# A change to a kernel

A Trainium2 kernel in raw Bass. Each change is traced through the code before it is run; then its result is given, and at the end why.

## The inputs

From the reference program:

~~~python
D_MODEL = 1024
BATCH = 1
SEQ = 512
DEPTH = 2
GRID_W = 64
CTX_LEN = 256
EPS = 1e-6
NEG = -1e30
Q_BLOCK = 128
ROPE_DIM = 64
ROPE_THETA = 10000.0
A_HEADS = 8
A_KV_HEADS = 2
A_HEAD_DIM = ROPE_DIM
A_WINDOW = 128
B_HEADS = 4
B_HEAD_DIM = ROPE_DIM
C_HEADS = 4
C_Q_RANK = 256
C_KV_RANK = 128
C_NOPE_DIM = 128
C_ROPE_DIM = ROPE_DIM
C_V_DIM = 128
D_HEADS = 8
D_HEAD_DIM = 64
D_WIN_ROWS = 8
D_WIN_COLS = 16
MIX_EVEN = A_HEADS * A_HEAD_DIM + B_HEADS * 2 * B_HEAD_DIM
MIX_ODD = C_HEADS * C_V_DIM + D_HEADS * D_HEAD_DIM
EVEN_SPLITS = (A_HEADS * A_HEAD_DIM, A_KV_HEADS * A_HEAD_DIM, A_KV_HEADS * A_HEAD_DIM, B_HEADS * 2 * B_HEAD_DIM, B_HEADS * 2 * B_HEAD_DIM, B_HEADS * 2 * B_HEAD_DIM, MIX_EVEN)
ODD_SPLITS = (C_Q_RANK, C_KV_RANK, C_ROPE_DIM, D_HEADS * D_HEAD_DIM, D_HEADS * D_HEAD_DIM, D_HEADS * D_HEAD_DIM, MIX_ODD)
IN_EVEN = sum(EVEN_SPLITS)
IN_ODD = sum(ODD_SPLITS)
HEAD_DIM = 64
LRU_WIDTH = 512
LRU_BLOCKS = 8
LRU_BLOCK = LRU_WIDTH // LRU_BLOCKS
def setup_inputs(seed=0):
    out = dict(first_inputs(seed))
    for name, value in second_inputs(seed + 1).items():
        if name != "x":
            out[name + "_2"] = value
    return out
def setup_inputs(seed=0):
    import zlib
    import numpy as np
    out = dict(_drawn_inputs(seed))
    spreads = {}
    factors = {'ev_norm_g': 6.452,
     'ev_b_ada': 2.707,
     'ev_a_sink': 8.0,
     'ev_b_lambda': 8.0,
     'ev_b_subln_g': 7.434,
     'od_norm_g': 8.0,
     'od_b_ada': 4.064,
     'od_c_q_norm_g': 8.0,
     'od_c_kv_norm_g': 8.0,
     'od_d_rpb': 8.0,
     'l0_norm_mix_2': 3.319,
     'l0_norm_ffn_2': 4.245,
     'l0_mod_b_2': 3.597,
     'l0_conv_b_2': 8.0,
     'l0_lru_ba_2': 8.0,
     'l0_lru_bx_2': 8.0,
     'l0_cmp_pe_k_2': 8.0,
     'l0_cmp_w1_k_2': 4.308,
     'l0_cmp_w2_k_2': 4.307,
     'l1_norm_mix_2': 5.349,
     'l1_norm_ffn_2': 4.345,
     'l1_mod_b_2': 5.687}
    for name, (base, spread) in spreads.items():
        noise = np.random.default_rng([zlib.crc32(name.encode()), seed]).standard_normal(out[name].shape)
        drawn = base * np.exp(spread * noise) if base else spread * noise
        out[name] = jnp.asarray(drawn.astype(out[name].dtype))
    for name, factor in factors.items():
        out[name] = (out[name] * factor).astype(out[name].dtype)
    return out
~~~

## The kernel

This version passes the check below. Parts that the changes do not touch are left out, as marked.

~~~python
from contextlib import ExitStack
import numpy as np
import concourse.bass as bass
from concourse import mybir
F32 = mybir.dt.float32
F32R = mybir.dt.float32r
ALU = mybir.AluOpType
ACT = mybir.ActivationFunctionType
AXX = mybir.AxisListType.X
NEG = -1e30
LOW = -3e38
EPS = 1e-6
LAM_INIT = 0.2
NRING = 4
NADA = 2
NEARLY = 15
# ... lines 17 to 23 stand in the diff
    at = 0
    for name, n in (("c", 8), ("cc", 8), ("c2", 8), ("ev_g", 8), ("od_g", 8), ("l0m_g", 8), ("l0f_g", 8),
                    ("l1m_g", 8), ("l1f_g", 8), ("subln", 1), ("cq_g", 2), ("ckv_g", 1), ("conv_w", 16),
                    ("conv_b", 4), ("ba", 4), ("bx", 4), ("lam", 4), ("ev_b", 16),
# ... lines 28 to 32 left out
C_ID, C_ONE, C_COS, C_SIN, C_MA, C_CMP, C_DM, C_ROT, C_VALID = 0, 128, 256, 768, 1280, 1920, 2044, 2108, 2236
# ... lines 34 to 39 left out
class Stream:
# ... lines 41 to 44 left out
    def wait_ge(self, signal, event):
        if self.eng is None:
            return
        value = event if isinstance(event, int) else signal.at[event]
        if self.met.get(id(signal), 0) < value:
            self.met[id(signal)] = value
            self.eng.wait_ge(signal.sem, value)
    def then_inc(self, signal, event=None, by=1):
        signal.n += by
        if event is not None:
            signal.at[event] = signal.n
        if self.eng is not None:
            self.last.then_inc(signal.sem, by)
        return signal.n
    def matmul(self, out, lhsT, rhs, start, stop):
        if self.eng is not None:
            self.last = self.eng.matmul(out, lhsT, rhs, start=start, stop=stop, skip_group_check=True)
        return self
# ... lines 63 to 66 left out
    def activation(self, out, in_, func, bias=0.0, scale=1.0, accum=None):
        if self.eng is not None and accum is None:
            self.last = self.eng.activation(out, in_, func, bias=bias, scale=scale)
        elif self.eng is not None:
            self.last = self.eng.activation(out, in_, func, bias=bias, scale=scale, accum_out=accum)
        return self
    def tensor_tensor(self, out, a, b, op):
        if self.eng is not None:
            self.last = self.eng.tensor_tensor(out, a, b, op)
        return self
# ... lines 77 to 86 left out
    def tensor_copy(self, out, a):
        if self.eng is not None:
            self.last = self.eng.tensor_copy(out, a)
        return self
# ... lines 91 to 98 left out
    def tensor_reduce(self, out, a, axis, op, negate=False):
        if self.eng is not None and negate:
            self.last = self.eng.tensor_reduce(out, a, axis, op, negate=True)
        elif self.eng is not None:
            self.last = self.eng.tensor_reduce(out, a, axis, op)
        return self
# ... lines 105 to 120 left out
    def dma_start(self, out, in_):
        if self.eng is not None:
            self.last = self.eng.dma_start(out, in_)
        return self
# ... lines 125 to 129 left out
def _ring_plan():
    plan = []
# ... lines 132 to 139 stand in the diff
                         ("l1_wd", 12, 2048)):
        for j in EV_ORDER if name == "ev_in" else range(nch):
            plan.append((name, j, n))
    return plan
PLAN = _ring_plan()
FIRST = {}
for _i, (_name, _j, _n) in enumerate(PLAN):
    FIRST.setdefault(_name, _i)
# ... lines 148 to 154 stand in the diff
    if PLAN[_i][0] == "l1_ki":
        SPLIT_BEFORE[_i] = None
# ... lines 157 to 164 stand in the diff
SECOND = {"l0m": FIRST["l0_in1"] + 1, "l0f": FIRST["l0_gu"] + 1, "l1m": FIRST["l1_qi"] + 1, "l1f": FIRST["l1_gu"] + 1}
STAGES = {"ev": ("ev_ada", 0, ("c", "cc"), "ev_g"), "od": ("od_ada", 0, ("c", "cc"), "od_g"),
# ... lines 167 to 171 left out
    loads, steps, after = [], [], {}
# ... lines 173 to 216 left out
def program(nc, A, out_d):
    ctx = ExitStack()
    with ctx:
        def sb(name, n):
            return ctx.enter_context(nc.sbuf_tensor(name, [128, n], F32))
        def signal(name):
            return Signal(ctx.enter_context(nc.semaphore(name)))
# ... lines 224 to 232 left out
        WK, WKr = sb2("WK", 7680)
        ACC = sb("ACC", 1024)
        GATE, GATEr = sb2("GATE", 2048)
        CN = sb("CN", NCONST)
        VC = sb("VC", NVEC)
        SM = sb("SM", 344)
        EXQ, EXQr = sb2("EXQ", 960)
        PS = ctx.enter_context(nc.psum_tensor("PS", [128, 4096], F32))
        pe_product, pe_turned, pe_scores, pe_flipped, pe_attended = (
            signal(n) for n in ("pe_product", "pe_turned", "pe_scores", "pe_flipped", "pe_attended"))
        act_value, act_exp = signal("act_value"), signal("act_exp")
        dve_value, dve_mod, dve_max, dve_probs = (
            signal(n) for n in ("dve_value", "dve_mod", "dve_max", "dve_probs"))
        pool_value = signal("pool_value")
        of_pe = (pe_product, pe_turned, pe_scores, pe_flipped, pe_attended)
# ... lines 248 to 255 stand in the diff
        bias_in = [signal("bias_in0"), signal("bias_in1")]
# ... lines 257 to 263 stand in the diff
            for s in signals:
                s.at["end", stage] = s.n
        def since(e, stage):
            for s in (*of_pe, *of_act, *of_dve, *of_pool):
                e.wait_ge(s, ("end", stage))
        sm_at = [0]
        def small(n):
# ... lines 271 to 274 left out
        def vec(name, i=0, n=1):
            a, m = VEC[name]
            assert i + n <= m
            return VC[:, a + i:a + i + n]
        ident = CN[:, C_ID:C_ID + 128]
        ones = CN[:, C_ONE:C_ONE + 128]
# ... lines 281 to 304 left out
        l_e, l_s, l_q, l_p, m2sp, hba, hbx = (small(4) for _ in range(7))
# ... lines 306 to 316 left out
        def Hh(st, k, a=0, b=512):
            s = 768 if wide(st) else 512
            return Hr[:, k * s + a:k * s + b]
        def Hl(st, k, a=0, b=512, h=Hr, x=Xr, g=GBr, e=EXQr):
            if wide(st):
                return g[:, 10752 + k * 768 + a:10752 + k * 768 + b] if k < 7 else e[:, a:b]
            if k < 4:
                return h[:, 4096 + k * 512 + a:4096 + k * 512 + b]
            return x[:, 2048 + k * 512 + a:2048 + k * 512 + b]
# ... lines 326 to 331 left out
        def bank(i, a=0, b=512):
            return PS[:, i * 512 + a:i * 512 + b]
# ... lines 334 to 339 left out
        def ada_landed(i):
            return early_in[i] if i < NEARLY else ada_in[i % NADA]
        def ring_view(i, k):
            s, n = i % NRING, PLAN[i][2]
# ... lines 344 to 354 stand in the diff
            elif name == "l1_ki":
                place = GBr[:, 15360:15904] if h else EXQr[:, 0:544]
            elif name[3:] in ("gu", "wd"):
                place = GBr[:, 11264 + s * 2048 + h * 1024:12288 + s * 2048 + h * 1024]
            elif s == 0:
                return GBr[:, 0:6144].rearrange("p (k n) -> p k n", k=8)[:, h * k:h * k + k, 512:512 + n]
            elif name[:2] == "l1":
                place = WKr[:, 4608 + h * 1024:5632 + h * 1024]
            else:
                place = WKr[:, 4096:5120] if h == 0 else GBr[:, 15104:16128]
            return place[:, 0:k * n].rearrange("p (k n) -> p k n", k=k)
        def split_views(i):
            n, k, s = PLAN[i][2], 2 if PLAN[i][0][3:] == "wd" else 4, i % NRING
            out = []
            for h in range(1 if PLAN[i][0][3:] == "wd" and PLAN[i][1] % 6 == 5 else 2):
                z = slice(s * 2048 + h * n // 2, s * 2048 + (h + 1) * n // 2)
                w, lo = (R[:, z].rearrange("p (k n) -> p k n", k=k) for R in (RING, RINGr))
                out.append((w, hi_place(i, h, k, n // (2 * k)), lo))
            return out
        def split_weights(i, k):
            v = split_views(i)
            kh = k // 2
            return (lambda r, c: v[r // kh][1][:, r % kh, c]), (lambda r, c: v[r // kh][2][:, r % kh, c])
# ... lines 378 to 380 left out
        def rest_signal(i):
            return pool_value if rest_on_pool(i) else dve_value
# ... lines 383 to 491 left out
        def units_n():
            units = []
            for t in range(4):
                ob = 6 + t % 2
                for n in range(4):
# ... lines 497 to 500 left out
                    units.append(dict(
# ... lines 502 to 504 left out
                        scale=0.125, pv=pv, ob=ob, first=True, last=True, done=(4 + t, 0, 512) if n == 3 else None))
            return seated(units, "N")
        axp = lambda t, a, b: Bg(t * 516 + a, t * 516 + b)
        xc = lambda t: Bg(2064 + t * 512, 2064 + (t + 1) * 512)
        q0 = lambda t, a, b: Bg(4112 + t * 512 + a, 4112 + t * 512 + b)
        ks = lambda s, a, b: Bg(6160 + s * 512 + a, 6160 + s * 512 + b)
        v0 = 7184
# ... lines 512 to 518 stand in the diff
            for t in range(4):
# ... lines 520 to 617 left out
        def dest(tag, t, s0, n):
# ... lines 619 to 625 stand in the diff
                at, w = {"va": (va, 128), "vm": (vm, 512), "v0": (v0, 256)}[tag]
# ... lines 627 to 631 left out
            if tag in ("ga", "gm", "ag"):
# ... lines 633 to 640 stand in the diff
        def product(tag, t, s0, n):
            return bank(where["p", tag, t, s0], 0, n)
        def tensor(pe):
# ... lines 644 to 646 left out
            def next_bank(event, by):
                turn["at"] += 1
                b = turn["set"][turn["at"] % len(turn["set"])]
                take_bank(b, by)
                where[event] = b
                return b
# ... lines 653 to 656 left out
            def ada(n):
                for _ in range(n):
                    if cur.i == len(ADA_STEPS) or not ada_step():
                        break
# ... lines 661 to 711 left out
            def chunk_done(i):
                pe_product.at["chunk", i] = pe_product.n
            def fm_split(st, i, m, tag, t, by, segs=LOC, then=None):
                Wh, Wl = split_weights(i, 8)
                c = slice(m * 128, (m + 1) * 128)
                for gi, (s0, n) in enumerate(segs):
                    b = next_bank(("p", tag, t, s0), by(s0))
                    for k in range(8):
                        pe.wait_ge(rest_signal(i), ("rest", i, k // 4))
# ... lines 721 to 728 left out
            def fm_first(st, parts):
                for i, m, tag, t, by in parts:
                    next_bank(("p", tag, t, 0), by(0))
                for k in range(8):
                    pe.wait_ge(act_value, ("hh", st, k, 0))
                    for i, m, tag, t, by in parts:
                        (Wh, Wl), b, c = split_weights(i, 8), where["p", tag, t, 0], slice(m * 128, (m + 1) * 128)
                        pe.wait_ge(rest_signal(i), ("rest", i, k // 4))
                        pe.matmul(bank(b), Wh(k, c), Hh(st, k), k == 0, False)
                        pe.matmul(bank(b), Wl(k, c), Hh(st, k), False, False)
                for i, m, tag, t, by in parts:
                    Wh, b, c = split_weights(i, 8)[0], where["p", tag, t, 0], slice(m * 128, (m + 1) * 128)
# ... lines 741 to 744 left out
            def tm_split(st, i, c0, ncol, tag, by, tiles=range(4)):
                Wh, Wl = split_weights(i, 8)
# ... lines 747 to 757 left out
            def fm(i, ks_, m, tag, t, by, segs, src, ready, then=None):
                W = ring_view(i, ks_)
# ... lines 760 to 769 left out
            def tm(i, ks_, c0, ncol, tag, by, tiles, src, ready):
                W = ring_view(i, ks_)
# ... lines 772 to 792 left out
            def scores(tag, u, U):
                nh = len(U["heads"])
                for h in range(nh):
                    for d in range(U["nb"]):
                        by = (dve_max, ("masked", tag, u, h)) if U["masks"][h] is not None else (act_exp, ("exp", tag, u, h))
# ... lines 798 to 822 left out
            def products(tag, u, U):
                blocks, by = U["pv"], {}
# ... lines 825 to 1181 left out
            for t in range(2, 4):
                fm_split("l0m", FIRST["l0_in1"] + 1, t - 2, "ag", t, gated("ag", t))
            chunk_done(FIRST["l0_in1"] + 1)
            for j in range(2):
                i = FIRST["l0_in1"] + 2 + j
                for m in range(2):
# ... lines 1188 to 1236 stand in the diff
                for j in range(2):
                    pe.wait_ge(dve_value, ("hz", j))
                for g in range(2):
                    pe.matmul(bank(b1, 0, 31)[64 * g:64 * g + 64, :], W2[:, 0:64], hid2[0][:, g * 31:g * 31 + 31], True,
                              True)
# ... lines 1242 to 1259 stand in the diff
                for t in range(4):
                    pe.matmul(bank(b, t * 24, t * 24 + 24), gates_t[:, t * 128:(t + 1) * 128], ident[0:24, 0:24], True,
                              True)
# ... lines 1263 to 1282 stand in the diff
                for t in V0_AT.get(i, ()):
                    tm_split("l0m", FIRST["l0_in4"] + 1, 0, 256, "v0", lambda t: copied("v0", t, 0), (t,))
                    if t == 3:
                        chunk_done(FIRST["l0_in4"] + 1)
# ... lines 1287 to 1365 left out
        def scalar(act):
            cur = Cursor()
            def ada(n):
                for _ in range(n):
                    if cur.i == len(ADA_STEPS) or not ada_step():
                        break
# ... lines 1372 to 1390 left out
            def round_chunk(i):
                if i in split or not _is_split(i):
                    return
                split.add(i)
                act.wait_ge(ring_in[i % NRING], ("ring", i))
                if SPLIT_BEFORE[i] is not None:
                    act.wait_ge(pe_product, ("chunk", SPLIT_BEFORE[i]))
                for h, (w, hi, lo) in enumerate(split_views(i)):
                    act.activation(hi, w, ACT.Copy).then_inc(act_value, ("round", i, h))
# ... lines 1400 to 1416 left out
            def copy_out(tag, t, s0, n):
                if on_act(tag, t, s0):
                    act.wait_ge(pe_product, ("p", tag, t, s0))
                    act.activation(dest(tag, t, s0, n), product(tag, t, s0, n), ACT.Copy, scale=scaled(tag))
                    act.then_inc(act_value, ("e", tag, t, s0))
            def rope(tag, t, segs):
# ... lines 1423 to 1427 left out
                act.activation(WK[:, r % 2 * 1024:r % 2 * 1024 + 512], product(tag, t, 0, 512), ACT.Copy,
                               scale=scaled(tag))
# ... lines 1430 to 1437 left out
            def exps(tag, u, U, hs):
                nk, sm = U["nk"], sms[u % 4]
                for h in hs:
# ... lines 1441 to 1449 left out
                    act.activation(P_at(u, h, 0, nk), src, ACT.Exp, bias=nm,
                                   scale=-1.0 if negated(tag, U) else U["scale"], accum=su)
# ... lines 1452 to 1705 left out
                norm_tile("l0m", t, dve_value, ("x", "fin1", t))
# ... lines 1707 to 1715 left out
            for t in range(4):
                if t % 2 == 0:
                    round_chunk(FIRST["l0_in1"] + t // 2)
                    round_chunk(FIRST["l0_in1"] + t // 2 + 1)
                tmp = WK[:, t % 2 * 512:t % 2 * 512 + 512]
                act.wait_ge(pe_product, ("p", "ag", t, 0))
                if t > 1:
                    act.wait_ge(dve_value, ("e", "ag", t - 2, 0))
# ... lines 1724 to 1753 stand in the diff
                    act_value, ("lru", t, 0))
                act.wait_ge(pe_product, ("lru", t, 1))
                act.activation(w, bank(where["lru", t, 1]), ACT.Tanh, bias=hbx[:, t:t + 1], scale=0.5).then_inc(
                    act_value, ("lru", t, 1))
                act.wait_ge(dve_value, "m2sp")
                act.wait_ge(act_value, k)
                act.activation(u, u, ACT.Tanh, bias=m2sp[:, t:t + 1], scale=m2sp[:, t:t + 1]).then_inc(
# ... lines 1761 to 1779 stand in the diff
            def values_s(i):
# ... lines 1781 to 1847 left out
        def vector(dve):
            cur = Cursor()
            def own(k):
                dve.wait_ge(dve_value, k)
            def ada(n):
                for _ in range(n):
                    if cur.i == len(ADA_STEPS) or not ada_step():
                        break
# ... lines 1856 to 1871 left out
            def ada_chunk(st, grp, kind, cds, rows, j, kh, i):
                wv = ada_place(i).rearrange("p (k n) -> p k n", k=4)
                dve.wait_ge(ada_landed(i), ("ada_in", i))
                for k in range(4):
                    for n, cd in enumerate(cds):
                        a = ACC[:, rows[n] * 512 + j * 256:rows[n] * 512 + (j + 1) * 256]
                        if kh == 0 and k == 0:
                            if kind == 2:
                                dve.wait_ge(bias_in[rows[n]], ("bias", st, grp, rows[n]))
# ... lines 1881 to 1904 left out
            def rest(i):
                if i in split or not _is_split(i) or rest_on_pool(i):
                    return
                split.add(i)
                for h, (w, hi, lo) in enumerate(split_views(i)):
                    dve.wait_ge(act_value, ("round", i, h))
                    dve.tensor_tensor(lo, w, hi, ALU.subtract).then_inc(dve_value, ("rest", i, h))
# ... lines 1912 to 1941 left out
            def copy_out(tag, t, s0, n):
                if not on_act(tag, t, s0):
                    dve.wait_ge(pe_product, ("p", tag, t, s0))
                    if scaled(tag) == 1.0:
                        dve.tensor_copy(dest(tag, t, s0, n), product(tag, t, s0, n))
                    else:
                        dve.tensor_scalar(dest(tag, t, s0, n), product(tag, t, s0, n), scaled(tag), None, ALU.mult)
                    dve.then_inc(dve_value, ("e", tag, t, s0))
# ... lines 1950 to 1984 left out
                            dve.tensor_tensor_reduce(P_at(u, h, a0, a1), S[:, a0:a1], mask, -U["scale"], init, ALU.add,
                                                     ALU.min, nm)
# ... lines 1987 to 1993 left out
                        k = dve.tensor_scalar(nm, m, -U["scale"], None, ALU.mult).then_inc(dve_max)
# ... lines 1995 to 2180 left out
            dve.tensor_scalar(lamn, lamn, -LAM_INIT, None, ALU.add).then_inc(dve_value, "lam")
# ... lines 2182 to 2237 left out
                norm_tile("od", t)
# ... lines 2239 to 2323 left out
                norm_tile("l0m", t)
# ... lines 2325 to 2346 left out
            for t in range(4):
# ... lines 2348 to 2353 left out
                own(dve.tensor_scalar(xc(t), axp(t, 0, 512), vec("conv_w", t * 4), vec("conv_b", t), ALU.mult,
                                      ALU.add).then_inc(dve_value))
# ... lines 2356 to 2367 stand in the diff
                own(dve.tensor_scalar(l_s, l_e, 2.0, None, ALU.add).then_inc(dve_value))
                own(dve.reciprocal(l_s, l_s).then_inc(dve_value))
                own(dve.tensor_tensor(l_s, l_s, l_e, ALU.mult).then_inc(dve_value))
# ... lines 2371 to 2376 left out
                own(dve.tensor_scalar(l_q, lam, -1.0, 0.0, ALU.mult, ALU.max).then_inc(dve_value))
                own(dve.scalar_tensor_tensor(l_q, l_p, 2.0, l_q, ALU.mult, ALU.add).then_inc(dve_value))
# ... lines 2379 to 2400 stand in the diff
                own(dve.tensor_scalar(g, g, 0.044715, 1.0, ALU.mult, ALU.add).then_inc(dve_value))
                dve.tensor_tensor(g, g, z, ALU.mult).then_inc(dve_value, ("hid g", j))
# ... lines 2403 to 2411 stand in the diff
                f0 = f0s[t]
                dve.wait_ge(act_value, ("lru u", t))
                own(dve.tensor_scalar(rr, u, -1.0, 1.0, ALU.mult, ALU.add).then_inc(dve_value))
                c = dve.reciprocal(rr, rr).then_inc(dve_value)
                dve.wait_ge(act_value, ("lru", t, 1))
                own(dve.scalar_tensor_tensor(w, w, 1.0, xc(t), ALU.add, ALU.mult).then_inc(dve_value))
                f1 = dve.tensor_scalar(f0, w[:, 0:1], 0.5, None, ALU.mult).then_inc(dve_value)
                dve.wait_ge(act_value, ("lru sq", t))
# ... lines 2420 to 2424 left out
                dve.tensor_copy(w[:, 0:1], f0).then_inc(dve_value)
                own(dve.scalar_tensor_tensor(u, u, 1.0, rr, ALU.add, ALU.mult).then_inc(dve_value))
# ... lines 2427 to 2448 stand in the diff
                for t in V0_AT.get(i - 1, ()):
# ... lines 2450 to 2452 left out
            close(of_dve, "att S")
# ... lines 2454 to 2489 left out
            dve.tensor_copy(Bg(wi + 8, wi + 32), bank(where["wi turned"], 0, 24)).then_inc(dve_value, "wi")
# ... lines 2491 to 2521 left out
        def gpsimd(pool):
            cur = Cursor()
            def own():
                if pool_value.n:
                    pool.wait_ge(pool_value, pool_value.n)
            def ada(n):
                for _ in range(n):
                    if cur.i == len(ADA_STEPS) or not ada_step():
                        break
# ... lines 2531 to 2547 left out
            def rest(i):
                if i in split or not _is_split(i) or not rest_on_pool(i):
                    return
                split.add(i)
                for h, (w, hi, lo) in enumerate(split_views(i)):
                    own()
                    pool.wait_ge(act_value, ("round", i, h))
                    pool.tensor_tensor(lo, w, hi, ALU.subtract).then_inc(pool_value, ("rest", i, h))
# ... lines 2556 to 2645 left out
                norm_tile("od", t)
# ... lines 2647 to 2707 left out
                norm_tile("l0m", t)
# ... lines 2709 to 2759 left out
        def sync(sp):
            cur = Cursor()
            ring_at = [0]
            def ada(n):
                for _ in range(n):
                    if cur.i == len(ADA_STEPS) or not ada_step():
                        break
# ... lines 2767 to 2773 left out
            def ada_step():
# ... lines 2775 to 2778 left out
                if what == "chunk":
                    if j == 0 and kh == 0:
                        for _, s2, g2, kind2, _, rows2, *_ in READY[st, grp]:
                            for n in rows2 if kind2 == 2 else ():
                                w, c0 = STAGES[s2][0], STAGES[s2][1] + g2 * 512
                                sp.wait_ge(pool_value, ("acc", s2, g2, n))
                                sp.dma_start(ACC[0:1, n * 512:(n + 1) * 512], A[w + "_b"][:, c0:c0 + 512])
                                sp.then_inc(bias_in[n], ("bias", s2, g2, n), 16)
                    if i >= NEARLY:
                        sp.wait_ge(dve_mod, ("chunk", i))
                        ada_load(i + NADA)
                return what != "sum"
            def load():
                i = ring_at[0]
                ring_at[0] += 1
                if i < len(PLAN):
                    name, j, n = PLAN[i]
                    s = i % NRING
                    if i >= NRING:
                        sp.wait_ge(pe_product, ("chunk", i - NRING))
                    sp.dma_start(RING[:, s * 2048:s * 2048 + n], A[name][j]).then_inc(ring_in[s], ("ring", i), 16)
            def rpb(h):
                r = raw_at(h)
                for z in range(2):
                    src = bass.AP(tensor=A["rpb"].tensor, offset=h * 593 + 16, ap=[[1, 64], [31, 15], [1, 64]])
                    dst = r[64 * z:64 * z + 64, 64 * z:64 * z + 960].rearrange("p (r c) -> p r c", c=64)
                    sp.dma_start(dst, src).then_inc(rpb_in[h % 6], ("rpb", h), 16)
# ... lines 2806 to 2814 left out
            sp.dma_start(VC[:, :], A["vec"]).then_inc(const_in, by=16)
            sp.dma_start(CN[:, 0:256], A["const"][:, 0:256]).then_inc(const_in, "const", 16)
            for t in range(6):
                src = A["x"][t * 128:(t + 1) * 128, :] if t < 4 else A["ctx"][(t - 4) * 128:(t - 3) * 128, :]
                sp.dma_start(Xt(t), src).then_inc(x_in, "x", 16)
# ... lines 2820 to 2822 left out
            sp.dma_start(sk, brow(A["sink"], 8)).then_inc(lam_in, by=16)
            sp.dma_start(blam, brow(A["blam"], 256)).then_inc(lam_in, "lam", 16)
# ... lines 2825 to 2827 left out
            sp.dma_start(CN[:, 256:NCONST], A["const"][:, 256:NCONST]).then_inc(tables_in, "tables", 16)
            for i in range(2):
                load()
            sp.wait_ge(pe_product, "early used")
# ... lines 2832 to 2861 left out
            for j in range(4):
                for h in (2 * j, 2 * j + 1):
                    ada(4)
                    if h < 4:
                        sp.wait_ge(pool_value, ("raw", h))
# ... lines 2867 to 2870 left out
            load()
            for h in range(4, 8):
                sp.wait_ge(pool_value, ("raw", h))
                rpb(h)
# ... lines 2875 to 2887 stand in the diff
                load()
# ... lines 2889 to 2902 left out
            sp.wait_ge(pe_product, ("chunk", FIRST["l1_gu"] + 21))
            sp.dma_start(H[:, 0:1024], brow(A["fin2"], 1024)).then_inc(fin_in["fin2"], "fin2", 16)
            for t in range(4):
                sp.wait_ge(dve_value, ("x", "fin2", t))
                sp.dma_start(out_d[t * 128:(t + 1) * 128, :], Xt(t)).then_inc(stored[t], "stored", 16)
            for t in range(4):
                sp.wait_ge(stored[t], "stored")
# ... lines 2910 to 2945 left out
def _constants():
# ... lines 2947 to 2965 left out
    kc = np.arange(64)
# ... lines 2967 to 2975 left out
def _layout(i):
# ... lines 2977 to 2979 left out
    vecs = dict(c=fm(i["c"]), cc=fm(i["c_ctx"]), c2=fm(i["c_2"]), ev_g=fm(i["ev_norm_g"]), od_g=fm(i["od_norm_g"]),
# ... lines 2981 to 2985 left out
                lam=fm(i["l0_lru_lambda_2"]), ev_b=fm(i["ev_b_ada"][..., :2048]),
# ... lines 2987 to 3060 left out
~~~

## The check

Each version is built for the chip and then run in the instruction-level simulator with its race detector on. The run must end, and the outputs must be finite and agree with the reference within bounds. A version can fail by a data race, a semaphore race, a deadlock, NaN or inf, wrong values, a read of memory that it has not written, or a refusal by the build. The simulator fills memory that was never written with NaN and refuses most reads of bytes that still belong to an earlier tile.

## Change 1, to the kernel above

~~~diff
--- before.py
+++ after.py
@@ -17,7 +17,7 @@
 FIRST_GROUPS = (0, 2, 1, 3)
 EARLY_AT = {**{i: 11 + i for i in range(4)}, **{i: i - 1 for i in range(8, 12)}, **{i: i - 4 for i in range(4, 8)},
             **{i: i - 8 for i in range(12, 15)}}
-SPLIT = ("l0_in1", "l0_in2", "l0_in3", "l0_gts", "l0_in4", "l1_ki", "l1_qi", "l1_kv", "l1_q1", "l0_gu", "l0_wd", "l1_gu", "l1_wd")
+SPLIT = ("l0_in1", "l0_in2", "l0_in3", "l0_in4", "l1_ki", "l1_qi", "l1_kv", "l1_q1", "l0_gu", "l0_wd", "l1_gu", "l1_wd")
 GELU_C = 0.7978845608028654
 VEC = {}
 def _vec_layout():
@@ -132,8 +132,8 @@
     for name, nch, n in (("ev_in", 13, 2048), ("ev_out", 4, 2048), ("od_in1", 2, 2048), ("od_gm", 1, 2048),
                          ("od_qb", 1, 1536), ("od_kvb", 1, 1024), ("od_in2", 9, 2048), ("od_out", 4, 2048),
                          ("l0_in1", 6, 2048),
-                         ("l0_cw1a", 1, 2048), ("l0_in2", 1, 2048), ("l0_cw1b", 1, 2048), ("l0_cw2", 1, 160),
-                         ("l0_in3", 1, 2048), ("l0_lru", 1, 1024), ("l0_gts", 1, 192), ("l0_in4", 2, 2048),
+                         ("l0_cw1a", 1, 2048), ("l0_in2", 1, 2048), ("l0_cw1b", 1, 2048),
+                         ("l0_in3", 1, 2048), ("l0_in4", 2, 2048),
                          ("l0_out", 4, 2048), ("l0_gu", 22, 2048), ("l0_wd", 12, 2048),
                          ("l1_ki", 1, 1088), ("l1_qi", 2, 2048), ("l1_kv", 1, 2048), ("l1_q1", 4, 2048),
                          ("l1_out", 4, 2048), ("l1_gu", 22, 2048),
@@ -148,7 +148,7 @@
 def _is_split(i):
     return PLAN[i][0] in SPLIT or PLAN[i][0] == "ev_in" and PLAN[i][1] < 3
 def _side(i):
-    return (i + (PLAN[i][0] in ("l0_in2", "l0_in3", "l0_in4"))) % 2
+    return (i + (PLAN[i][0] == "l0_in2")) % 2
 SPLIT_BEFORE = {}
 _held = [None, None]
 for _i in range(len(PLAN)):
@@ -157,8 +157,6 @@
     elif _i == FIRST["l1_qi"]:
         SPLIT_BEFORE[_i] = None
         _held[_i % 2] = _i
-    elif _i == FIRST["l0_gts"]:
-        SPLIT_BEFORE[_i] = None
     elif _is_split(_i):
         SPLIT_BEFORE[_i] = _held[_side(_i)]
         _held[_side(_i)] = _i
@@ -248,8 +246,8 @@
         of_act = (act_value, act_exp)
         of_dve = (dve_value, dve_mod, dve_max, dve_probs)
         of_pool = (pool_value,)
-        const_in, lam_in, tables_in, x_in = (
-            signal(n) for n in ("const_in", "lam_in", "tables_in", "x_in"))
+        const_in, lam_in, tables_in, x_in, small_in = (
+            signal(n) for n in ("const_in", "lam_in", "tables_in", "x_in", "small_in"))
         ring_in = [signal(f"ring_in{i}") for i in range(NRING)]
         early_in = [signal(f"early_in{i}") for i in range(NEARLY)]
         ada_in = [signal(f"ada_in{i}") for i in range(NADA)]
@@ -257,7 +255,7 @@
         rpb_in = [signal(f"rpb_in{i}") for i in range(6)]
         fin_in = {n: signal(n + "_in") for n in ("fin1", "fin2")}
         stored = [signal(f"stored{t}") for t in range(4)]
-        every = (*of_pe, *of_act, *of_dve, *of_pool, const_in, lam_in, tables_in, x_in, *ring_in, *early_in, *ada_in, *bias_in,
+        every = (*of_pe, *of_act, *of_dve, *of_pool, const_in, lam_in, tables_in, x_in, small_in, *ring_in, *early_in, *ada_in, *bias_in,
                  *rpb_in, *fin_in.values(), *stored)
         where = {}
         def close(signals, stage):
@@ -344,11 +342,7 @@
             return RING[:, s * 2048:s * 2048 + n].rearrange("p (k n) -> p k n", k=k)
         def hi_place(i, h, k, n):
             name, s = PLAN[i][0], _side(i)
-            if name == "l0_in2" and h == 0:
-                place = GATEr[:, 0:1024]
-            elif name == "l0_gts":
-                place = WKr[:, 7424 + h * 96:7520 + h * 96]
-            elif i == 2:
+            if i == 2:
                 place = GATEr[:, h * 1024:h * 1024 + 1024]
             elif name == "ev_in":
                 place = WKr[:, 2048 + s * 2048 + h * 1024:3072 + s * 2048 + h * 1024]
@@ -512,7 +506,11 @@
         hid = [Bg(8208 + i * 64, 8208 + i * 64 + 62) for i in range(2)]
         hid2 = [Bg(8336 + i * 64, 8336 + i * 64 + 62) for i in range(2)]
         kct, vct, gts = Bg(8464, 8495), Bg(8496, 8624), 8624
-        kc2 = [WK[:, 5120 + i * 1024:6144 + i * 1024] for i in range(2)]
+        kc2 = [WK[:, 5120 + i * 768:5888 + i * 768].rearrange("p (u c) -> p c u", c=3) for i in range(2)]
+        lruw = GATE[:, 0:1024].rearrange("p (k n) -> p k n", k=8)
+        W2, places = EXQ[:, 0:128], lambda j: EXQ[:, 128 + j * 16:144 + j * 16]
+        gts_w, gts_hi, gts_lo = (R.rearrange("p (k n) -> p k n", k=8)
+                                 for R in (EXQ[:, 160:352], WKr[:, 7424:7616], EXQr[:, 160:352]))
         causal = maskA[:, 128:640]
         def units_s():
             units = []
@@ -619,7 +617,7 @@
             if isinstance(tag, tuple):
                 what, j = tag
                 if what == "kc":
-                    return kc2[j][:, t * 512:(t + 1) * 512]
+                    return kc2[j][:, t, :]
                 at = (vb if what == "vb" else vd) + t * 512 + j * 256
                 return Bg(at, at + 256)
             if tag in ("va", "vm", "v0"):
@@ -633,8 +631,6 @@
                 return Gt(t, s0, s0 + n)
             return {"qa": qa, "qb": qb, "kb": kb, "cq": cq, "ckv": ckv, "qn": qn, "qr": qr, "kn": kn, "qd": qd,
                     "kd": kd, "q0": q0, "ks": ks, "qi": qi, "q1": q1}[tag](t, s0, s0 + n)
-        def pe_weights(j):
-            return WK[:, 7168 + j * 128:7296 + j * 128]
         def cw1(j):
             return FIRST["l0_cw1b" if j else "l0_cw1a"]
         gates_t, wi_t = WK[0:24, 5120:5632], WK[0:8, 6656:7040]
@@ -1188,49 +1184,45 @@
                     t = 2 * j + m
                     fm_split("l0m", i, m, "ax", t, lambda s0: copied("ax", t, s0))
                 chunk_done(i)
+            def lru_tile(t):
+                pe.wait_ge(small_in, "small")
+                pe.wait_ge(dve_value, ("xc", t))
+                for z in range(2):
+                    b = next_bank(("lru", t, z), [(act_value, ("lru", t, z))])
+                    pe.matmul(bank(b), lruw[:, 4 * z + t, :], xc(t), True, True)
+                    pe.then_inc(pe_product, ("lru", t, z))
             for j in range(2):
                 i = FIRST["l0_in1"] + 4 + j
+                lru_tile(j)
                 for g in range(2):
                     fm_split("l0m", i, g, ("kc", j), g, lambda s0: [(act_value, ("e", ("kc", j), g, 0)),
                                                                      (dve_value, ("e", ("kc", j), g, 0))])
                 chunk_done(i)
-            i2 = FIRST["l0_cw2"]
-            W2 = ring_view(i2, 1)[:, 0, :]
             iq = FIRST["l0_in2"]
             Qh, Ql = split_weights(iq, 8)
             for j in range(2):
                 i, c = cw1(j), slice(j * 128, (j + 1) * 128)
                 W = ring_view(i, 16)
-                kv = kc2[j].rearrange("p (g t) -> p g t", g=2)
                 pe.wait_ge(ring_in[i % NRING], ("ring", i))
+                pe.wait_ge(dve_value, ("places", j))
                 for g in range(2):
                     pe.wait_ge(act_value, ("e", ("kc", j), g, 0))
                     pe.wait_ge(dve_value, ("e", ("kc", j), g, 0))
                 b1 = next_bank(("hid", j), [(dve_value, ("hid", j))])
-                b2 = next_bank(("pe", j), [(dve_value, ("hid", j))])
                 b = next_bank(("p", "q0", j, 0), copied("q0", j, 0))
                 for k in range(8):
                     for l in (2 * k, 2 * k + 1):
-                        pe.matmul(bank(b1, 0, 62), W[:, l, :], kv[:, :, 2 * l:2 * l + 481:16], l == 0, l == 15)
+                        pe.matmul(bank(b1, 0, 93), W[:, l, :], kc2[j][:, :, l:l + 241:8], l == 0, l == 15)
+                    if k == 7:
+                        pe.then_inc(pe_product, ("hid", j))
+                        chunk_done(i)
                     pe.wait_ge(rest_signal(iq), ("rest", iq, k // 4))
                     pe.matmul(bank(b), Qh(k, c), Hh("l0m", k), k == 0, False)
                     pe.matmul(bank(b), Qh(k, c), Hl("l0m", k), False, False)
                     pe.matmul(bank(b), Ql(k, c), Hh("l0m", k), False, k == 7)
                 pe.then_inc(pe_product, ("p", "q0", j, 0))
-                pe.wait_ge(dve_value, ("pe weights", j))
-                pe.matmul(bank(b2, 0, 1), pe_weights(j), ones[:, 0:1], True, True)
-                pe.then_inc(pe_product, ("hid", j))
-                chunk_done(i)
+                lru_tile(2 + j)
             chunk_done(iq)
-            def lru_tile(t):
-                i = FIRST["l0_lru"]
-                W = ring_view(i, 8)
-                pe.wait_ge(ring_in[i % NRING], ("ring", i))
-                pe.wait_ge(dve_value, ("xc", t))
-                for z in range(2):
-                    b = next_bank(("lru", t, z), [(act_value, ("lru", t, z))])
-                    pe.matmul(bank(b), W[:, 4 * z + t, :], xc(t), True, True)
-                    pe.then_inc(pe_product, ("lru", t, z))
             def compressed():
                 b1 = next_bank("kct", [(dve_value, "kct")])
                 b2 = next_bank("vct", [(dve_value, "vct")])
@@ -1242,18 +1234,14 @@
                     pe.matmul(bank(b2, g * 64, g * 64 + 64)[0:31, :], hid2[1][:, g * 31:g * 31 + 31], W2[:, 64:128],
                               True, True)
                 pe.then_inc(pe_product, "kct")
-                chunk_done(i2)
             def branch_gates():
-                i = FIRST["l0_gts"]
-                Wh, Wl = split_weights(i, 8)
-                c, b = slice(0, 24), next_bank(("p", "gts", 0, 0), [(act_value, "gts")])
+                b = next_bank(("p", "gts", 0, 0), [(act_value, "gts")])
+                pe.wait_ge(dve_value, "gts lo")
                 for k in range(8):
-                    pe.wait_ge(rest_signal(i), ("rest", i, k // 4))
-                    pe.matmul(bank(b)[0:24, :], Wh(k, c), Hh("l0m", k), k == 0, False)
-                    pe.matmul(bank(b)[0:24, :], Wh(k, c), Hl("l0m", k), False, False)
-                    pe.matmul(bank(b)[0:24, :], Wl(k, c), Hh("l0m", k), False, k == 7)
+                    pe.matmul(bank(b)[0:24, :], gts_hi[:, k, :], Hh("l0m", k), k == 0, False)
+                    pe.matmul(bank(b)[0:24, :], gts_hi[:, k, :], Hl("l0m", k), False, False)
+                    pe.matmul(bank(b)[0:24, :], gts_lo[:, k, :], Hh("l0m", k), False, k == 7)
                 pe.then_inc(pe_product, ("p", "gts", 0, 0))
-                chunk_done(i)
             def branch_gates_turned():
                 pe.wait_ge(act_value, "gts")
                 b = next_bank("gts turned", [(dve_value, "gts")])
@@ -1263,20 +1251,15 @@
                 pe.then_inc(pe_product, "gts turned")
             i = FIRST["l0_in3"]
             fm_split("l0m", i, 0, "q0", 2, lambda s0: copied("q0", 2, s0))
-            lru_tile(0)
-            compressed()
-            lru_tile(1)
             fm_split("l0m", i, 1, "q0", 3, lambda s0: copied("q0", 3, s0))
             chunk_done(i)
-            lru_tile(2)
+            compressed()
+            branch_gates()
             i = FIRST["l0_in4"]
             fm_split("l0m", i, 0, "ks", 0, lambda s0: copied("ks", 0, s0))
-            lru_tile(3)
-            chunk_done(FIRST["l0_lru"])
-            branch_gates()
+            branch_gates_turned()
             fm_split("l0m", i, 1, "ks", 1, lambda s0: copied("ks", 1, s0))
             chunk_done(i)
-            branch_gates_turned()
             close(of_pe, "proj S")
             since(pe, "proj S")
             def values_s(i):
@@ -1724,30 +1707,25 @@
                 act.activation(tmp, product("ag", t, 0, 512), ACT.Square).then_inc(act_value, ("o2", "ag", t))
                 act.wait_ge(dve_value, ("gelu", "ag", t))
                 act.activation(tmp, tmp, ACT.Tanh, scale=GELU_C).then_inc(act_value, ("tanh", "ag", t, 0))
+            k = act.activation(l_e, vec("lam", 0, 4), ACT.Abs).then_inc(act_value)
+            act.wait_ge(act_value, k)
+            act.activation(l_e, l_e, ACT.Exp, scale=-1.0).then_inc(act_value, "lam e")
             for t in range(4):
                 if t % 2 == 0:
                     round_chunk(FIRST["l0_in1"] + 3 + t // 2)
                 copy_out("ax", t, 0, 512)
-            for j in range(2):
-                round_chunk(FIRST["l0_in1"] + 5 + j)
-                for g in range(2):
-                    act.wait_ge(pe_product, ("p", ("kc", j), g, 0))
-                    act.activation(dest(("kc", j), g, 0, 512)[0:64, :], product(("kc", j), g, 0, 512)[0:64, :], ACT.Copy)
-                    act.then_inc(act_value, ("e", ("kc", j), g, 0))
-            k = act.activation(l_e, vec("lam", 0, 4), ACT.Abs).then_inc(act_value)
-            act.wait_ge(act_value, k)
-            act.activation(l_e, l_e, ACT.Exp, scale=-1.0).then_inc(act_value, "lam e")
-            round_chunk(FIRST["l0_in2"])
-            for j in range(2):
+            def evens(j, g):
+                act.wait_ge(pe_product, ("p", ("kc", j), g, 0))
+                act.activation(dest(("kc", j), g, 0, 512)[0:64, :], product(("kc", j), g, 0, 512)[0:64, 0:512:2], ACT.Copy)
+                act.then_inc(act_value, ("e", ("kc", j), g, 0))
+            def hidden(j):
                 act.wait_ge(dve_value, ("hid g", j))
                 act.activation(hid2[j], hid2[j], ACT.Tanh, scale=GELU_C).then_inc(act_value, ("hid", j))
-                copy_out("q0", j, 0, 512)
-                if j == 0:
-                    round_chunk(FIRST["l0_in3"])
             def lru_tile(t):
                 wb = t % 2 * 2048
                 u, w, rr, sq = (WK[:, wb + z * 512:wb + (z + 1) * 512] for z in range(4))
-                act.wait_ge(dve_value, ("lru", t - 2) if t > 1 else ("pe weights", 1))
+                if t > 1:
+                    act.wait_ge(dve_value, ("lru", t - 2))
                 act.wait_ge(dve_value, "hb")
                 act.wait_ge(pe_product, ("lru", t, 0))
                 k = act.activation(u, bank(where["lru", t, 0]), ACT.Tanh, bias=hba[:, t:t + 1], scale=0.5).then_inc(
@@ -1761,19 +1739,31 @@
                     act_value, ("lru u", t))
                 act.wait_ge(pool_value, ("lru sq", t))
                 act.activation(sq, sq, ACT.Sqrt).then_inc(act_value, ("lru sq", t))
+            round_chunk(FIRST["l0_in1"] + 5)
+            lru_tile(0)
+            evens(0, 0)
+            evens(0, 1)
+            round_chunk(FIRST["l0_in2"])
+            act.wait_ge(small_in, "small")
+            act.activation(gts_hi, gts_w, ACT.Copy).then_inc(act_value, "gts hi")
+            evens(1, 0)
+            evens(1, 1)
+            lru_tile(1)
+            round_chunk(FIRST["l0_in3"])
+            hidden(0)
+            copy_out("q0", 0, 0, 512)
+            lru_tile(2)
+            hidden(1)
+            copy_out("q0", 1, 0, 512)
+            round_chunk(FIRST["l0_in4"])
             copy_out("q0", 2, 0, 512)
-            lru_tile(0)
-            lru_tile(1)
+            lru_tile(3)
             copy_out("q0", 3, 0, 512)
-            round_chunk(FIRST["l0_gts"])
-            round_chunk(FIRST["l0_in4"])
-            lru_tile(2)
-            copy_out("ks", 0, 0, 512)
             round_chunk(FIRST["l0_in4"] + 1)
-            lru_tile(3)
             act.wait_ge(pe_product, ("p", "gts", 0, 0))
             act.activation(gates_t, bank(where["p", "gts", 0, 0])[0:24, :], ACT.Tanh, scale=0.5)
             act.then_inc(act_value, "gts")
+            copy_out("ks", 0, 0, 512)
             copy_out("ks", 1, 0, 512)
             close(of_act, "proj S")
             since(act, "proj S")
@@ -2356,12 +2346,10 @@
                 for k in range(1, 4):
                     own(dve.scalar_tensor_tensor(xc(t), axp(t, k, k + 512), vec("conv_w", t * 4 + k), xc(t), ALU.mult,
                                                  ALU.add).then_inc(dve_value, ("xc", t)))
-            for j in range(2):
-                rest(i + 5 + j)
-                for g in range(2):
-                    dve.wait_ge(pe_product, ("p", ("kc", j), g, 0))
-                    dve.tensor_copy(dest(("kc", j), g, 0, 512)[64:128, 0:511], product(("kc", j), g, 0, 512)[64:128, 1:])
-                    dve.then_inc(dve_value, ("e", ("kc", j), g, 0))
+            def odds(j, g):
+                dve.wait_ge(pe_product, ("p", ("kc", j), g, 0))
+                dve.tensor_copy(dest(("kc", j), g, 0, 512)[64:128, :], product(("kc", j), g, 0, 512)[64:128, 1:512:2])
+                dve.then_inc(dve_value, ("e", ("kc", j), g, 0))
             def minus_two_softplus():
                 lam = vec("lam", 0, 4)
                 dve.wait_ge(act_value, "lam e")
@@ -2379,22 +2367,10 @@
                 dve.tensor_scalar(m2sp, l_q, -2.0, None, ALU.mult).then_inc(dve_value, "m2sp")
                 dve.tensor_scalar(hba, vec("ba", 0, 4), 0.5, None, ALU.mult).then_inc(dve_value)
                 dve.tensor_scalar(hbx, vec("bx", 0, 4), 0.5, None, ALU.mult).then_inc(dve_value, "hb")
-            rest(FIRST["l0_in2"])
-            minus_two_softplus()
-            i2 = FIRST["l0_cw2"]
-            W2 = ring_view(i2, 1)[:, 0, :]
-            for j in range(2):
-                i = cw1(j)
-                each = WK[:, 0:2048].rearrange("p (l o) -> p l o", l=16)
-                by = W2[:, 128 + j * 16:144 + j * 16].rearrange("p (l o) -> p l o", o=1).broadcast_to([128, 16, 128])
-                dve.wait_ge(ring_in[i2 % NRING], ("ring", i2))
-                dve.wait_ge(ring_in[i % NRING], ("ring", i))
-                own(dve.tensor_tensor(each, ring_view(i, 16), by, ALU.mult).then_inc(dve_value))
-                dve.tensor_reduce(pe_weights(j), each.rearrange("p l o -> p o l"), AXX, ALU.add)
-                dve.then_inc(dve_value, ("pe weights", j))
+            def hidden(j):
                 z, g, pb = hid[j], hid2[j], pbs[j]
                 dve.wait_ge(pe_product, ("hid", j))
-                own(dve.tensor_copy(pb, bank(where["pe", j], 0, 1)).then_inc(dve_value))
+                own(dve.tensor_copy(pb, bank(where["hid", j], 62, 63)).then_inc(dve_value))
                 own(dve.tensor_scalar(z, bank(where["hid", j], 0, 62), pb, None, ALU.add).then_inc(
                     dve_value, ("hid", j)))
                 own(dve.tensor_tensor(g, z, z, ALU.mult).then_inc(dve_value))
@@ -2403,9 +2379,6 @@
                 dve.wait_ge(act_value, ("hid", j))
                 own(dve.scalar_tensor_tensor(g, g, 1.0, z, ALU.add, ALU.mult).then_inc(dve_value))
                 dve.tensor_scalar(g, g, 0.5, None, ALU.mult).then_inc(dve_value, ("hz", j))
-                copy_out("q0", j, 0, 512)
-                if j == 0:
-                    rest(FIRST["l0_in3"])
             def lru_tile(t):
                 wb = t % 2 * 2048
                 u, w, rr, sq = (WK[:, wb + z * 512:wb + (z + 1) * 512] for z in range(4))
@@ -2427,22 +2400,38 @@
                 own(dve.tensor_tensor_scan(rr, u, w, 0.0, ALU.mult, ALU.add).then_inc(dve_value))
                 dve.scalar_tensor_tensor(Gt(t, 0, 512), rr, 0.5, Gt(t, 0, 512), ALU.mult, ALU.mult)
                 dve.then_inc(dve_value, ("lru", t))
+            rest(i + 5)
+            minus_two_softplus()
+            dve.wait_ge(small_in, "small")
+            for j in range(2):
+                dve.tensor_copy(kc2[j][:, 2, 0:16], places(j)).then_inc(dve_value, ("places", j))
+            odds(0, 0)
+            lru_tile(0)
+            odds(0, 1)
+            rest(FIRST["l0_in2"])
+            dve.wait_ge(act_value, "gts hi")
+            dve.tensor_tensor(gts_lo, gts_w, gts_hi, ALU.subtract).then_inc(dve_value, "gts lo")
+            odds(1, 0)
+            odds(1, 1)
+            lru_tile(1)
+            rest(FIRST["l0_in3"])
+            hidden(0)
+            copy_out("q0", 0, 0, 512)
+            lru_tile(2)
+            hidden(1)
+            copy_out("q0", 1, 0, 512)
+            rest(FIRST["l0_in4"])
             copy_out("q0", 2, 0, 512)
-            lru_tile(0)
+            copy_out("q0", 3, 0, 512)
             dve.wait_ge(pe_product, "kct")
             dve.tensor_copy(kct, bank(where["kct"], 0, 31)).then_inc(dve_value, "kct")
             dve.tensor_copy(vct[0:31, :], bank(where["vct"], 0, 128)[0:31, :]).then_inc(dve_value, "vct")
-            lru_tile(1)
-            copy_out("q0", 3, 0, 512)
-            rest(FIRST["l0_gts"])
-            rest(FIRST["l0_in4"])
-            lru_tile(2)
-            copy_out("ks", 0, 0, 512)
             lru_tile(3)
-            copy_out("ks", 1, 0, 512)
             dve.wait_ge(pe_product, "gts turned")
             dve.tensor_scalar(Bg(gts, gts + 96), bank(where["gts turned"], 0, 96), 0.5, 0.5, ALU.mult, ALU.add)
             dve.then_inc(dve_value, "gts")
+            copy_out("ks", 0, 0, 512)
+            copy_out("ks", 1, 0, 512)
             close(of_dve, "proj S")
             since(dve, "proj S")
             def values_s(i):
@@ -2875,13 +2864,19 @@
             ada_until(ADA_AFTER["od", 5])
             since(sp, "att N")
             sp.dma_start(H[:, 0:1024], brow(A["fin1"], 1024)).then_inc(fin_in["fin1"], "fin1", 16)
-            for t in range(3):
-                ada(1)
-            for j in range(4):
+            ada(1)
+            ada(1)
+            load()
+            ada(1)
+            for j in range(3):
                 load()
             cur.allowed |= {"l0f"}
             ada_until(ADA_AFTER["l0m", 3])
-            for j in range(15):
+            since(sp, "out od")
+            sp.dma_start(GATE[:, 0:1024], A["l0_lru"][0]).then_inc(small_in, by=16)
+            sp.dma_start(EXQ[:, 0:160], A["l0_cw2"][0]).then_inc(small_in, by=16)
+            sp.dma_start(EXQ[:, 160:352], A["l0_gts"][0]).then_inc(small_in, "small", 16)
+            for j in range(12):
                 load()
             ada_until(ADA_AFTER["l0m", 5])
             for j in range(4):
~~~

### Trace

1. The hunks, in diff order.
- `SPLIT` and `PLAN` lose `l0_gts`, `l0_cw2` and `l0_lru`; `_side` and `SPLIT_BEFORE` change.
- `small_in` is added, also to `every`.
- `hi_place` loses its two special places.
- `kc2` becomes three interleaved columns; `lruw` (GATE), `W2`/`places`/`gts_w`/`gts_lo` (EXQ) and `gts_hi` (WK) are new; `dest` follows and `pe_weights` goes.
- PE: `lru_tile` moves earlier, the hidden matmul has 93 columns, `compressed` and the gates are reordered.
- ACT and DVE: `evens`/`odds`, `hidden` and `lru_tile` are reordered.
- SP: loads move and three small DMAs are added.

2. Chunk numbers. Counting the new `PLAN`: `l0_in1` is 35..40, `l0_cw1a` 41, `l0_in2` 42, `l0_cw1b` 43, `l0_in3` 44, `l0_in4` 45 and 46, `l0_out` 47..50. Do the loads still add up? Taking 4 plus 12 loads from 35 ends at 50, the last `l0_out`; the old 4 plus 15 from 35 ended at 53, the old last `l0_out`. The three removed chunks equal the three removed loads, so later loads keep their phase.

3. Sides. 35..40 give 1,0,1,0,1,0; 42 gives (42+1)%2 = 1; 44 gives 0, 45 gives 1, 46 gives 0. `SPLIT_BEFORE` is therefore 42←39, 44←40, 45←42, 46←44. Chunk 42 h=0 now lies at WK 4096:5120. The LRU tiles end at 2048+2048 = 4096 and `kc2` begins at 5120, so neither overlaps. The round waits for chunk 39, the previous holder.

4. Ring. Load 45 waits for chunk 41, load 46 for chunk 42, load 44 for 40, load 43 for 39. PE finishes 41 and 43 inside the `j` loop and 42 after it, and none of those needs 45 or 46. No cycle there.

5. The small DMAs. Three increments of 16 on `small_in`, and every wait is for "small" = 48. The Trainium skill's DMA page warns that a shared semaphore's intermediate value says nothing about which DMA landed; 48 is the full sum, so all three have landed. `since(sp, "out od")` precedes them, which orders earlier users of GATE and EXQ through that stage. `od_out` loads must precede it: the four loads 35..38 already wait for chunks 31..34, so `od_out` is in the ring.

6. When is `lruw` free? PE reads it last in `lru_tile(3)`, at j = 1, before `chunk_done(iq)`. Chunk 42's event is taken from `pe_product.n` after that tile's increments. The old in2 half lived in the same GATE bytes until the same event, so a writer that waits for it also covers the new reads. The gate's writer is left out.

7. `kc2` indices. Each is 768 wide, viewed c=3, u=256. Evens write partitions 0:64 with `0:512:2`, 256 elements; odds write 64:128 with `1:512:2`, 256 elements. The matmul takes `l:l+241:8`: l=0 gives 0..240, l=7 gives 7..247, l=15 gives 15..255, 31 each. Position l+8n is tokens 2l+16n and 2l+1+16n, what the old slice `2 * l:2 * l + 481:16` read. Output is 3*31 = 93 columns; c=2, n=0 is column 62, the sum over l of W[:, l, :] against `places` at l. That equals the removed multiply, reduce and ones product, and `bank(where["hid", j], 62, 63)` reads it.

8. Does c=2 hold written bytes beyond u=15? `places` fills only 0:16, yet n from 1 to 30 reads up to u=255, at WK 5120..5887 and 5888..6655. These results land in columns 63..92, which nobody reads. Words below 6144 were written by the `ev_in` chunk 1 hi half at 4096:6144, but through `WKr`, not through the `WK` that `kc2` reads. For 6144..6655 the earlier writers stand in left-out lines; the buffer has served the earlier stages' work. The print does not settle this alone, and it stays the main doubt. Ordering against old writers follows from "out od" through `small_in`.

9. Writers of `kc2` against PE: PE waits for ("places", j) and for both engines' "e" events of both g. `gates_t` later overwrites WK[0:24, 5120:5632]; ACT waits for ("p", "gts", 0, 0), whose PE increment follows the hidden matmuls. Ordered. The interleaved words of `places` and `evens` are disjoint addresses.

10. The removed wait on ("pe weights", 1). `lru_tile(0)` on ACT writes WK 0:1024, the "ag" temporaries DVE read. It waits for "hb", a later `dve_value` than every ("e", "ag", t). The `each` buffer is gone. Closed.

11. Gates. ACT writes `gts_hi` at WK 7424:7616 (limit 7680); DVE waits for "gts hi", writes `gts_lo` in place element for element, and PE waits for "gts lo". Both operands are written through F32R views, as for the ring chunks.

12. Deadlock by order. PE: lru0, kc00, kc01, lru1, kc10, kc11, hid0, q00, lru2, hid1, q01, lru3, q02, q03, kct, vct, gts, ks0, turned, ks1. ACT takes evens(1,*) before lru 1, so lru 1's two banks stay held while kc10 and kc11 are issued: four live banks at once. The bank set is unseen; a set of four is sufficient, since hid0 then waits for lru 1 after kc11. Continuing at four: hid1 waits for hid0, which DVE frees after rest(44), whose round needs chunk 40 only. lru3 waits for lru2, freed before hidden(1). ACT's round(45) needs chunk 42, reached after lru3's issue. kct waits for lru3's tanh, which follows q02's copy. Turned waits for ACT's "gts", which precedes ACT's ks0 copy; DVE takes turned before ks1, and ks1 waits for vct. No cycle.

13. DVE's first trip: `rest(i + 5)` needs round 40, first in ACT's new list; `minus_two_softplus` needs "lam e", now before the ax copies. `hidden(1)` follows `lru_tile(2)`, which needs ACT's tile 2, itself waiting only for ("lru", 0) and earlier work. The pool part ("lru sq") is unseen and unchanged.

14. PSUM: evens and odds read one bank on partitions 0:64 and 64:128. The Trainium skill's PSUM page says different quadrants of one bank may be accessed together. `hid` is released only after the second read of its bank.

15. SP's load placed between `ada(1)` calls waits for chunk 31; the DVE order around it is left out, and no cycle shows in the print.

16. Weighing: indices, events, sides and waits agree. The riskiest access is the 93-column read of `kc2`'s third column; its needed elements are covered by `pe.wait_ge(dve_value, ("places", j))`, and its remainder feeds only unused columns. The forecast is a pass, with unseen earlier writes of WK as the residual risk.

Verdict before the run: it passes the check (chance of passing: 68 in 100).

### Result

The version failed with a data race.

~~~text
RaceCondition: Single-core race (core 0)
WRITE(GBr_51) without proper synchronization with prior op READ(GBr_51) which is PE instruction #6048, but this WRITE is only synchronized with PE instructions through #6043.
Prior Instruction I-7277 :  PE Matmult out=[dt.float32@PS_set+3072:[[4096, 128], [1, 512]]] in=[dt.float32r@RINGr_52_set+6656:[[8192, 128], [1, 512]], dt.float32r@GBr_51_set+1280:[[16128, 128], [1, 128]]] start_tensor_calc=False stop_tensor_calc=False tile_size=(128, 128) tile_position=(0, 0) 
Current Instruction I-12374 : ACT Activation wait:S[ring_in2]>=352 out=[dt.float32r@GBr_51_set+512:[[16128, 128], [768, 4], [1, 256]]] in=[dt.float32@RING_set+4096:[[8192, 128], [1, 1024]], 0, 1, 0] func=ActivationFunctionType.Copy  update:S[act_value]++1
Prior Instruction Traceback:
  File 
~~~

## Trying a fix

The message's write is ACT's `activation(hi, w, ACT.Copy)` in `round_chunk`. It reads slot 2 and waits for `ring_in2` at 352 = 22 loads of 16, which is chunk 2 + 21*4 = 86, the first `l1_qi`. Its target, offset 512 with rows of 768, is the side-0 place in GBr. The prior read, #6048, uses slot 3 as weights. Load 86 waits only for chunk 82, so that read likely belongs to chunk 83, an `l0_wd`. Removing three chunks from `PLAN` moved `l1_qi` from 89 to 86 and flipped its side from WKr to GBr, while its `SPLIT_BEFORE` stays `None`. The repair can restore the later chunks' sides. `_held[_i % 2]` makes the same raw-parity assumption. The traceback is cut.

~~~diff
--- before.py
+++ after.py
@@ -149,5 +149,5 @@
     return PLAN[i][0] in SPLIT or PLAN[i][0] == "ev_in" and PLAN[i][1] < 3
 def _side(i):
-    return (i + (PLAN[i][0] == "l0_in2")) % 2
+    return (i + (PLAN[i][0] == "l0_in2" or i > FIRST["l0_in4"] + 1)) % 2
 SPLIT_BEFORE = {}
 _held = [None, None]
@@ -157,5 +157,5 @@
     elif _i == FIRST["l1_qi"]:
         SPLIT_BEFORE[_i] = None
-        _held[_i % 2] = _i
+        _held[_side(_i)] = _i
     elif _is_split(_i):
         SPLIT_BEFORE[_i] = _held[_side(_i)]
~~~

Chunk 86 returns to side 1, the WKr place at 4608, and chunk 87 takes side 0 and waits for chunk 83, exactly as 90 waited for 86 before. `l0_gu` starts on side 0 behind chunk 46, matching the old order, and chunks 35 to 46 keep their sides. Left-out code that tests a chunk's parity or ring slot directly could still hide a second fault, as could the WK and EXQ reuse after the new layout. These weigh less than the restored order. Chance of passing: 83 in 100.

The patched version passed the check.

The run confirms that the two `_side` hunks together cure the race; the patched version was not run on a chip. Each later chunk gets the side, and each later split chunk the predecessor, that it had before the change, three numbers on. No part of the change is given up. No run tested the `_held` hunk alone. The try's attribution of read #6048 to chunk 83 is inferred; the lines that would show it are left out.

## Why change 1 failed

The rule, from the code and the message: an engine's write needs a wait that covers another engine's earlier reads of its bytes, and `SPLIT_BEFORE[_i] = None` leaves `round_chunk` only its ring wait, which covers PE through the chunk four earlier.

Before the change this line was safe because the first `l1_qi`, then chunk 89, fell on side 1, in `WKr[:, 4608 + h * 1024:5632 + h * 1024]`. Of the `l1` chunks, the first to take the side-0 place in GBr was chunk 90, which waited for chunk 86.

On a chip the weights can overwrite an operand still to be read: the Trainium skill's overview calls unsynchronised access to the same memory a real hazard.

The trace in hindsight. Step 2 went wrong: "The three removed chunks equal the three removed loads, so later loads keep their phase." The counts of chunks and loads do match, but later chunks keep neither side nor slot, since three is odd and not a multiple of `NRING`. Step 3 recomputed sides only for 35..46.

Carrying the count on to `l1_qi` gives 86, side 0, with no wait on its place beyond the ring's.

Step 16's "indices, events, sides and waits agree" therefore claimed more than was checked. Step 12's four-bank set is an assumption, not shown. Step 8's doubt about the remainder of `kc2`'s third column also stands in the patched version, which passed, so it was no failure for this check.

To carry over. When entries leave a list whose index parity chooses a buffer, recompute side, slot and predecessor for every later entry to the end of the list, first for those whose guard is set to None.
